# A change to a kernel

A Trainium2 kernel in Tile. Each change is traced through the code before it is run; then its result is given, and at the end why.

## The inputs

From the reference program:

~~~python
D_MODEL = 1024
BATCH = 1
SEQ = 512
DEPTH = 1
CHUNK = 64
Q_BLOCK = 128
EPS = 1e-6
N_BRANCHES = 4
BRANCH_WIDTH = D_MODEL // 4
HEADS = 4
HEAD_DIM = BRANCH_WIDTH // HEADS
D_FF = 4 * D_MODEL
DN_DK = HEAD_DIM
DN_DV = HEAD_DIM
CONV_K = 4
MLA_NOPE = HEAD_DIM
MLA_ROPE = HEAD_DIM // 2
MLA_V = HEAD_DIM
MLA_Q_LORA = D_MODEL // 4
MLA_KV_LORA = D_MODEL // 8
ROPE_THETA = 10000.0
GLA_DK = HEAD_DIM // 2
GLA_DV = HEAD_DIM
GLA_RANK = 16
GLA_TAU = 16.0
FOX_DH = HEAD_DIM
IN_SIZES = (
    HEADS * (2 * DN_DK + DN_DV), HEADS * DN_DV, HEADS, HEADS,
    MLA_Q_LORA, MLA_KV_LORA, MLA_ROPE,
    HEADS * GLA_DK, HEADS * GLA_DK, HEADS * GLA_DV, HEADS * GLA_DV, GLA_RANK,
    HEADS * FOX_DH, HEADS * FOX_DH, HEADS * FOX_DH, HEADS,
)
IN_WIDTH = sum(IN_SIZES)
kernel_name = 'hybrid_gated_parallel_mixer_block'
_drawn_inputs = setup_inputs
def setup_inputs(seed: int = 0) -> dict:
    key = jax.random.key(seed)
    ks = jax.random.split(key, 24)
    L, D, f32 = DEPTH, D_MODEL, jnp.float32
    def nrm(i, shape, scale):
        return jax.random.normal(ks[i], shape, f32) * scale
    def gain(i, shape):
        return 1.0 + 0.1 * jax.random.normal(ks[i], shape, f32)
    conv_width = HEADS * (2 * DN_DK + DN_DV)
    dt = jnp.exp(jax.random.uniform(ks[7], (L, HEADS), f32, math.log(1e-3), math.log(1e-1)))
    return {
        'x': nrm(0, (BATCH, SEQ, D), 1.0),
        'norm_mix_pre': gain(1, (L, D)),
        'norm_mix_post': gain(2, (L, D)),
        'norm_mlp_pre': gain(3, (L, D)),
        'norm_mlp_post': gain(4, (L, D)),
        'w_in': nrm(5, (L, D, IN_WIDTH), D ** -0.5),
        'dn_conv': nrm(8, (L, CONV_K, conv_width), CONV_K ** -0.5),
        'dn_a_log': jnp.log(jax.random.uniform(ks[6], (L, HEADS), f32, 1.0, 16.0)),
        'dn_dt_bias': dt + jnp.log(-jnp.expm1(-dt)),
        'dn_norm': gain(9, (L, DN_DV)),
        'mla_q_norm': gain(10, (L, MLA_Q_LORA)),
        'mla_w_q_up': nrm(11, (L, MLA_Q_LORA, HEADS * (MLA_NOPE + MLA_ROPE)), MLA_Q_LORA ** -0.5),
        'mla_kv_norm': gain(12, (L, MLA_KV_LORA)),
        'mla_w_kv_up': nrm(13, (L, MLA_KV_LORA, HEADS * (MLA_NOPE + MLA_V)), MLA_KV_LORA ** -0.5),
        'gla_w_gate_up': nrm(14, (L, GLA_RANK, HEADS * GLA_DK), GLA_RANK ** -0.5),
        'gla_gate_bias': nrm(15, (L, HEADS * GLA_DK), 0.1),
        'gla_norm': gain(16, (L, GLA_DV)),
        'fox_f_bias': jax.random.uniform(ks[17], (L, HEADS), f32, 1.0, 3.0),
        'w_branch_up': nrm(18, (L, N_BRANCHES, BRANCH_WIDTH, D), BRANCH_WIDTH ** -0.5),
        'w_gate': nrm(19, (L, N_BRANCHES, D, D), D ** -0.5),
        'b_gate': nrm(20, (L, N_BRANCHES, D), 0.1),
        'w_out': nrm(21, (L, D, D), D ** -0.5),
        'w_mlp_in': nrm(22, (L, D, D_FF), D ** -0.5),
        'w_mlp_out': nrm(23, (L, D_FF, D), D_FF ** -0.5),
    }
def setup_inputs(seed=0):
    import zlib
    import numpy as np
    out = dict(_drawn_inputs(seed))
    spreads = {}
    factors = {'mla_q_norm': 4.922,
     'mla_kv_norm': 3.642,
     'gla_gate_bias': 9.902,
     'dn_norm': 3.928,
     'gla_w_gate_up': 4.146,
     'gla_norm': 3.641,
     'fox_f_bias': 24.096}
    for name, (base, spread) in spreads.items():
        noise = np.random.default_rng([zlib.crc32(name.encode()), seed]).standard_normal(out[name].shape)
        drawn = base * np.exp(spread * noise) if base else spread * noise
        out[name] = jnp.asarray(drawn.astype(out[name].dtype))
    for name, factor in factors.items():
        out[name] = (out[name] * factor).astype(out[name].dtype)
    return out
~~~

## The kernel

This version passes the check below. Parts that the changes do not touch are left out, as marked.

~~~python
import math
from contextlib import ExitStack
import concourse.bass as bass
import concourse.tile as tile
from concourse import mybir
from concourse._compat import with_exitstack
F32 = mybir.dt.float32
F32R = mybir.dt.float32r
I32 = mybir.dt.int32
AF = mybir.ActivationFunctionType
ALU = mybir.AluOpType
AX = mybir.AxisListType
PSUM = bass.MemoryType.PSUM
P = 128
D = 1024
S = 512
KD = D // P
NT = S // P
H = 4
C = 64
NCH = S // C
DFF = 4 * D
EPS = 1e-6
NEG = -1.0e30
DN_Q, DN_Z, DN_B, DN_A = 0, 768, 1024, 1028
M_CQ, M_CKV, M_KPE = 1032, 1288, 1416
G_Q, G_K, G_V, G_G, G_LR = 1448, 1576, 1704, 1960, 2216
X_Q, X_K, X_V, X_F = 2232, 2488, 2744, 3000
_CO = {}
# ... lines 30 to 41 stand in the diff
    import numpy as np
    c = np.zeros((P, NCONST), np.float32)
    def put(name, a):
        o, w = _CO[name]
        c[:, o:o + w] = a
    i = np.arange(P)
    s, q = i[:, None], i[None, :]
    same = (s // C) == (q // C)
    put("ident", np.eye(P))
    put("maskA", np.where(same & (q > s), 0.0, NEG))
    put("maskQ", np.where(same & (q >= s), 0.0, NEG))
    put("maskF", np.where(q <= s, 0.0, NEG))
# ... lines 54 to 72 left out
    rowc = np.zeros((P, 4), np.float32)
    rowc[96:100, 0] = -1.0
    rowc[100:104, 0] = 1.0
    rowc[104:108, 0] = -1.0
    rowc[0:4, 1] = -math.log(8.0)
    rowc[:, 2] = EPS
    put("rowc", rowc)
    t = np.arange(S)
    dm = np.zeros((P, S), np.float32)
    dm[:] = (t % C != 0)[None, :]
    dm[96:100] = 1.0
    dm[104:108] = 0.0
    put("dmask", dm)
    inv = 1.0 / (np.float32(10000.0) ** (np.arange(0, 32, 2, dtype=np.float32) / np.float32(32)))
    ang = t.astype(np.float32)[None, :] * inv.astype(np.float32)[:, None]
# ... lines 88 to 113 stand in the diff
    pe, dve, act, pool, sp = nc.tensor, nc.vector, nc.scalar, nc.gpsimd, nc.sync
    dbg = dbg or {}
    def mark(name):
        if "marks" in dbg:
            dbg["marks"].append((int(nc.next_id()), name))
    def dump(name, ap):
        if name in dbg:
            sp.dma_start(out=dbg[name], in_=ap)
    const = ctx.enter_context(tc.tile_pool(name="const", bufs=1))
    wpool = ctx.enter_context(tc.tile_pool(name="wpool", bufs=1))
    big = ctx.enter_context(tc.tile_pool(name="big", bufs=1))
    small = ctx.enter_context(tc.tile_pool(name="small", bufs=1))
    psp = ctx.enter_context(tc.tile_pool(name="psp", bufs=1, space=PSUM))
    def ps_acc():
        return psp.tile([P, 512], F32, name="acc", tag="acc", bufs=3)
    def ps_sm():
        return psp.tile([P, 512], F32, name="sm", tag="sm", bufs=5)
    def big_tile(name, dt):
        return big.tile([P, KD, S], dt, name=name, tag="big", bufs=2)
    def tiny(name, cols=1):
        return small.tile([P, cols], F32, name=name, tag=f"tiny{cols}", bufs=8)
    def split(hi, lo, src, hi_src=None):
        act.copy(out=hi, in_=src)
# ... lines 137 to 143 stand in the diff
    xs = []
    for t in range(NT):
# ... lines 146 to 155 stand in the diff
    pool.dma_start(out=vrow[V_QN:V_QN + 2], in_=vr(I["mla_q_norm"][0]))
    pool.dma_start(out=vrow[V_KN:V_KN + 1], in_=I["mla_kv_norm"])
    pool.dma_start(out=vrow[V_GB:V_GB + 1], in_=I["gla_gate_bias"])
    for e in range(2):
        pool.dma_start(out=vrow[V_DN:V_DN + 1, C * e:C * e + C], in_=I["dn_norm"])
        pool.dma_start(out=vrow[V_GN:V_GN + 1, C * e:C * e + C], in_=I["gla_norm"])
    rowb = const.tile([P, 4], F32, name="rowb")
    pool.memset(rowb, 0.0)
    colv = lambda a: a.rearrange("l h -> h l")
# ... lines 165 to 182 stand in the diff
    vec = lambda r: vecs[:, r:r + 1]
    vecn = lambda r: vneg[:, r:r + 1]
    w_in = I["w_in"][0]
    def raw_tile():
        return wpool.tile([P, 1024], F32, name="raw", tag="raw", bufs=4)
    def raw_cols(w, c0):
        rv = raw_tile().rearrange("p (k c) -> p k c", k=KD)
        sp.dma_start(out=rv, in_=w.rearrange("(k p) c -> p k c", p=P)[:, :, c0:c0 + P])
        return rv
    def w_split(rv):
        hi = wpool.tile([P, 1024], F32R, name="whi", tag="whi", bufs=3)
        lo = wpool.tile([P, 1024], F32R, name="wlo", tag="wlo", bufs=3)
        shape = rv.shape
        n = 1
        for d in shape[1:]:
            n *= d
        if len(shape) == 3:
            hv = hi[:, 0:n].rearrange("p (k c) -> p k c", k=shape[1])
            lv = lo[:, 0:n].rearrange("p (k c) -> p k c", k=shape[1])
        else:
            hv, lv = hi[:, 0:n], lo[:, 0:n]
        split(hv, lv, rv)
        return hv, lv
    def stat_tiles(w, c0, ncol):
        for c in range(c0, c0 + ncol, P):
            yield w_split(raw_cols(w, c))
# ... lines 209 to 212 left out
    def proj(wt, rh, rl, sl=slice(0, S)):
        ps = ps_acc()
        hi, lo = wt
        for k in range(KD):
            mm3(ps[:, sl], hi[:, k], lo[:, k], rh[:, k, sl], rl[:, k, sl], k == 0, k == KD - 1)
        return ps
    hh = big_tile("hh", F32R)
    hl = big_tile("hl", F32R)
# ... lines 221 to 225 left out
    def transpose_norm(src, dh, dl, t, gain_row, scratch):
        ssq = tiny("ssq")
        hb = scratch.tile([P, D], F32, name="hb", tag="hb", bufs=3)
        act.activation(out=hb, in_=src, func=AF.Square, accum_out=ssq)
        r = rms_cols(ssq, D, "rstd")
        dve.tensor_scalar(out=hb, in0=src, scalar1=r, scalar2=None, op0=ALU.mult)
        for g in range(2):
            ps = ps_sm()
            for k in range(4):
                kk = g * 4 + k
                pe.transpose(out=ps[:, k * P:(k + 1) * P], in_=hb[:, kk * P:(kk + 1) * P], identity=ident)
            for k in range(4):
                kk = g * 4 + k
                ts = slice(t * P, (t + 1) * P)
                act.activation(out=dh[:, kk, ts], in_=ps[:, k * P:(k + 1) * P], func=AF.Copy, scale=vec(gain_row + kk))
# ... lines 241 to 274 stand in the diff
            rv = raw_tile().rearrange("p (k c) -> p k c", k=4)
            sp.dma_start(out=rv, in_=w_in.rearrange("(k p) c -> p k c", p=P)[:, 4 * a:4 * a + 4, c0:c0 + 256])
            ws.append(w_split(rv))
        for t in range(NT):
            ps = ps_acc()
            for k in range(KD):
                hi, lo = ws[k // 4]
                ts = slice(t * P, (t + 1) * P)
                mm3(ps[:, 0:256], hh[:, k, ts], hl[:, k, ts], hi[:, k % 4], lo[:, k % 4], k == 0, k == KD - 1)
            act.copy(out=vtok[g][:, t], in_=ps[:, 0:256])
    def silu(dst, src):
        sg = tmp("sg")
        act.activation(out=sg, in_=src, func=AF.Exp, scale=-1.0)
        act.activation(out=sg, in_=sg, func=AF.Ln, bias=1.0)
        act.activation(out=sg, in_=sg, func=AF.Exp, scale=-1.0)
        dve.tensor_tensor(out=dst, in0=src, in1=sg, op=ALU.mult)
    def softplus(dst, z, rows):
        e, l, m = tmp("sp_e")[rows], tmp("sp_l")[rows], tmp("sp_m")[rows]
        act.activation(out=e, in_=z, func=AF.Abs)
        act.activation(out=e, in_=e, func=AF.Exp, scale=-1.0)
        act.activation(out=l, in_=e, func=AF.Ln, bias=1.0)
        dve.tensor_scalar(out=m, in0=e, scalar1=-0.25, scalar2=1.0 / 3.0, op0=ALU.mult, op1=ALU.add)
        dve.tensor_tensor(out=m, in0=m, in1=e, op=ALU.mult)
        dve.scalar_tensor_tensor(out=m, in0=m, scalar=-0.5, in1=e, op0=ALU.add, op1=ALU.mult)
        dve.scalar_tensor_tensor(out=m, in0=m, scalar=1.0, in1=e, op0=ALU.add, op1=ALU.mult)
        dve.tensor_scalar(out=e, in0=e, scalar1=1.0 / 32.0, scalar2=None, op0=ALU.is_lt)
        dve.copy_predicated(out=l, mask=e.bitcast(I32), data=m)
        dve.scalar_tensor_tensor(out=dst, in0=z, scalar=0.0, in1=l, op0=ALU.max, op1=ALU.add)
    mark("dnproj")
# ... lines 304 to 318 stand in the diff
    wv = w_in.rearrange("(k p) c -> p k c", p=P)
    for dst, src, n in ((0, M_KPE, 32), (32, M_KPE + 16, 16), (48, M_KPE, 16), (64, G_LR, 16),
                        (96, X_F, 4), (100, DN_A, 4), (104, DN_B, 4)):
# ... lines 322 to 341 stand in the diff
                      in0=gch[:, :, C - 1:C].broadcast_to([32, NCH, C]), in1=gch, op=ALU.subtract)
    ps = ps_sm()
    for m in range(4):
        sq = tmp("sq")
        act.activation(out=sq, in_=qkvT[m], func=AF.Square)
        pe.matmul(out=ps[0:32], lhsT=cv("ind", 32 * m, 32 * m + 32), rhs=sq, start=m == 0, stop=m == 3)
    act.activation(out=RF[0:32], in_=ps[0:32], func=AF.Ln, bias=eps_col[0:32])
    dve.tensor_scalar(out=RF[0:32], in0=RF[0:32], scalar1=-0.5,
                      scalar2=cst[0:32, _CO["rowc"][0] + 1:_CO["rowc"][0] + 2], op0=ALU.mult, op1=ALU.add)
    act.copy(out=RS[0:32], in_=RF[0:32])
    dve.tensor_tensor(out=RS[32:64], in0=RF[0:32], in1=RS[0:32].bitcast(F32), op=ALU.subtract)
    act.copy(out=RS[R9], in_=RF[R9])
    dve.tensor_tensor(out=RS[64:96], in0=RF[R9], in1=RS[R9].bitcast(F32), op=ALU.subtract)
    dump("RF", RF)
    mark("cols")
    cols = br.tile([P, NT, 16], F32, name="cols")
    ps = ps_sm()
    for j in range(NT):
        pe.matmul(out=ps[:, 16 * j:16 * j + 16], lhsT=RF[:, j * P:(j + 1) * P], rhs=cv("selcol"),
                  start=j == 0, stop=j == NT - 1, skip_group_check=True)
    pv = ps[:, 0:16 * NT].rearrange("p (j c) -> p j c", c=16)
    dve.tensor_copy(out=cols[:, :, 0:4], in_=pv[:, :, 0:4])
    act.activation(out=cols[:, :, 4:16], in_=pv[:, :, 4:16], func=AF.Exp)
# ... lines 365 to 378 stand in the diff
            dve.scalar_tensor_tensor(out=w_[:, js], in0=ps[:, js], scalar=cols[:, j, h:h + 1], in1=cv(mask),
                                     op0=ALU.add, op1=ALU.add)
        act.activation(out=w_, in_=w_, func=AF.Exp)
        p, r = h // 2, slice(C * (h % 2), C * (h % 2) + C)
        ps2 = ps_sm()
        for j in range(NT):
            js = slice(j * P, (j + 1) * P)
            pe.matmul(out=ps2[:, js], lhsT=qkvT[2 + p][r, js], rhs=qkvT[rhs_i + p][r, js], start=j == 0,
                      stop=j == NT - 1, skip_group_check=True)
        dve.tensor_tensor(out=dst, in0=ps2, in1=w_, op=ALU.mult)
    dram = ctx.enter_context(tc.tile_pool(name="dram", bufs=1, space=bass.MemoryType.DRAM))
    d_a = dram.tile([8, 16, 16, 16], F32, name="d_a")
    d_x = dram.tile([2, 8, 16, 16, 16], F32, name="d_x")
    QK = []
    ATs = br.tile([P, H * NT, P], F32, name="ATs")
    XD = [br.tile([P, H * NT, P], F32, name=f"XD{z}") for z in range(2)]
    for z in range(2):
        pool.memset(XD[z], 0.0)
# ... lines 397 to 403 stand in the diff
    mark("inv16")
    zat = tmp("zat").rearrange("p (z s c) -> p z s c", z=2, s=16)
    za, zt = zat[:, 0], zat[:, 1]
    zx = tmp("zx").rearrange("p (z s c) -> p z s c", z=2, s=16)
    sp.dma_start(out=za, in_=d_a.rearrange("b g s c -> (b g) s c"))
    z0 = zx[:, 0]
    dve.memset(z0, 0.0)
    dve.memset(z0.rearrange("p s c -> p (s c)")[:, 0:256:17], 1.0)
    for c in range(15, 0, -1):
        w_ = 16 - c
        dve.tensor_tensor(out=zt[:, 0:c, 0:w_], in0=za[:, 0:c, c:c + 1].broadcast_to([P, c, w_]),
                          in1=z0[:, c:c + 1, c:16].broadcast_to([P, c, w_]), op=ALU.mult)
        dve.tensor_tensor(out=z0[:, 0:c, c:16], in0=z0[:, 0:c, c:16], in1=zt[:, 0:c, 0:w_], op=ALU.subtract)
    dve.tensor_copy(out=zx[:, 1], in_=z0.rearrange("p s c -> p c s"))
    sp.dma_start(out=d_x.rearrange("z b g s c -> (b g) z (s c)"), in_=zx.rearrange("p z s c -> p z (s c)"))
    for z in (1, 0):
        for b in range(8):
            bs = slice(16 * b, 16 * b + 16)
            sp.dma_start(out=XD[z][bs, :, bs], in_=d_x[z, b].rearrange("g s c -> s g c"))
# ... lines 423 to 436 stand in the diff
    kbg, vb = qkvT[2:4], qkvT[4:6]
    ktl = [slot("ktl", "ktl", 2) for _ in range(2)]
    for src, outs in ((kbg, ((kbg, 4), (ktl, 12))), (vb, ((vb, 8),))):
        for p in range(2):
            ps = ps_sm()
            for j in range(NT):
                pe.transpose(out=ps[:, j * P:(j + 1) * P], in_=src[p][:, j * P:(j + 1) * P], identity=ident)
            for lst, c0 in outs:
                dve.tensor_tensor(
                    out=lst[p].rearrange("p (j e c) -> p j e c", j=NT, e=2),
                    in0=ps.rearrange("p (j e c) -> p j e c", j=NT, e=2),
                    in1=cols[:, :, c0 + 2 * p:c0 + 2 * p + 2].unsqueeze(3).broadcast_to([P, NT, 2, C]),
                    op=ALU.mult)
    mark("horner")
    wT = []
    for h in range(H):
        x16, y = flat(XD[0], h), flat(XD[1], h)
        ps = ps_sm()
# ... lines 455 to 470 left out
        ps = ps_sm()
# ... lines 472 to 476 left out
        act.copy(out=vb[p].rearrange("p (j e c) -> p j e c", j=NT, e=2)[:, :, e],
                 in_=ps[:, 0:256].rearrange("p (j c) -> p j c", c=C))
        ps = ps_sm()
# ... lines 480 to 484 left out
        act.copy(out=wT[p][C * e:C * e + C], in_=ps[C * e:C * e + C])
    mark("recur")
    u = vb
    oT = qd
# ... lines 489 to 493 left out
    for n in range(NCH):
# ... lines 495 to 510 left out
        if n < NCH - 1:
# ... lines 512 to 515 left out
            for e in range(2):
                es = slice(C * e, C * e + C)
                for p in range(2):
                    dve.scalar_tensor_tensor(out=nxt[es, p, es], in0=cur[es, p, es], scalar=cd[es, p, n:n + 1],
                                             in1=psk[es, p * P + C * e:p * P + C * e + C], op0=ALU.mult, op1=ALU.add)
        if o == 1:
            js = slice(j * P, (j + 1) * P)
            for h in range(H):
                p, e = h // 2, h % 2
                pe.matmul(out=pso[C * e:C * e + C, p * P:(p + 1) * P], lhsT=u[p][:, j * P + C * e:j * P + C * e + C],
                          rhs=QK[h][:, js], start=False, stop=h == 3, skip_group_check=True)
            for p in range(2):
                act.copy(out=oT[p][:, js], in_=pso[:, p * P:(p + 1) * P])
# ... lines 529 to 537 stand in the diff
            act.activation(out=sq, in_=oT[p], func=AF.Square)
            ps = ps_sm()
            pe.matmul(out=ps, lhsT=cv("bd64"), rhs=sq, start=True, stop=True)
            act.activation(out=sq, in_=ps, func=AF.Ln, scale=1.0 / C, bias=eps_col)
            act.activation(out=sq, in_=sq, func=AF.Exp, scale=-0.5)
# ... lines 543 to 550 stand in the diff
            n = (j + 1) * P
            pts = []
            for e in range(2):
                ps = ps_sm()
                pe.matmul(out=ps[:, 0:n], lhsT=qT[e][0:rows, j * P:n], rhs=kT[e][0:rows, 0:n], start=True, stop=True)
                dve.tensor_tensor(out=ps[:, j * P:n], in0=ps[:, j * P:n], in1=mask, op=ALU.add)
                mx = tiny("mx")
                dve.tensor_reduce(out=mx, in_=ps[:, 0:n], axis=AX.X, op=ALU.max, negate=True)
                if scale != 1.0:
                    dve.tensor_scalar(out=mx, in0=mx, scalar1=scale, scalar2=None, op0=ALU.mult)
                pr = ap.tile([P, S], F32, name="prob", tag="prob", bufs=3)
                sm = tiny("rowsum")
                act.activation(out=pr[:, 0:n], in_=ps[:, 0:n], func=AF.Exp, bias=mx, scale=scale, accum_out=sm)
                dve.reciprocal(out=sm, in_=sm)
                dve.tensor_scalar(out=pr[:, 0:n], in0=pr[:, 0:n], scalar1=sm, scalar2=None, op0=ALU.mult)
                pst = ps_sm()
                for k in range(j + 1):
                    pe.transpose(out=pst[:, k * P:(k + 1) * P], in_=pr[:, k * P:(k + 1) * P], identity=ident)
                pt = ap.tile([P, S], F32, name="probT", tag="probT", bufs=4)
                act.copy(out=pt[:, 0:n], in_=pst[:, 0:n])
                pts.append(pt)
            psb = ps_sm()
            for e in range(2):
                for k in range(j + 1):
# ... lines 575 to 608 stand in the diff
    gB = gt_("gB")
    for n in range(NCH):
        cs = slice(C * n, C * n + C)
        dve.tensor_tensor_scan(out=gB[:, cs], data0=cv("ones", 0, C), data1=gz[:, cs], initial=0.0,
                               op0=ALU.mult, op1=ALU.add)
# ... lines 614 to 635 stand in the diff
        pe.transpose(out=ps[:, j * P:(j + 1) * P], in_=gt[:, j * P:(j + 1) * P], identity=ident)
    act.copy(out=ktg, in_=ps)
    at = []
    for h in range(H):
        hs = slice(32 * h, 32 * h + 32)
        a_ = gt_(f"gat{h}")
        pool.memset(a_, 0.0)
        ps = ps_sm()
        for j in range(NT):
            js = slice(j * P, (j + 1) * P)
            pe.matmul(out=ps[:, js], lhsT=k_in[hs, js], rhs=q_in[hs, js], start=j == 0, stop=j == NT - 1,
                      skip_group_check=True, tile_position=(32 * h, 0))
        dve.copy_predicated(out=a_.rearrange("p (j c) -> p j c", c=P),
                            mask=cv("inc").bitcast(I32).unsqueeze(1).broadcast_to([P, NT, P]),
# ... lines 650 to 653 left out
    for i in range(2):
        Sg.append(gp.tile([P, 256], F32, name=f"Sg{i}"))
    for n in range(NCH):
# ... lines 657 to 665 left out
        if n > 0:
            sm_ = gp.tile([P, 256], F32, name="Smask", tag="Smask", bufs=1)
            pool.tensor_tensor(out=sm_, in0=cur, in1=cv("bd32"), op=ALU.mult)
            for p in range(2):
                pe.matmul(out=pso[:, p * P + C * o:p * P + C * o + C], lhsT=sm_[:, p * P:(p + 1) * P],
                          rhs=q_in[:, C * n:C * n + C], start=False, stop=o == 1 and p == 1, skip_group_check=True)
        if n < NCH - 1:
            psk = ps_sm()
            pe.matmul(out=psk[:, 0:256], lhsT=ktg[rs, j * P:(j + 1) * P], rhs=vtok[0][rs, j], start=True, stop=True)
            if n == 0:
                dve.tensor_copy(out=nxt, in_=psk[:, 0:256])
            else:
                dve.scalar_tensor_tensor(out=nxt, in0=cur, scalar=cdg[:, n:n + 1], in1=psk[:, 0:256],
                                         op0=ALU.mult, op1=ALU.add)
# ... lines 680 to 696 stand in the diff
    for k in range(2):
        pool.tensor_copy(out=wq[:, k, 0:256].rearrange("p (h c) -> p h c", c=C), in_=wqv[:, k, :, 0:64])
        pool.tensor_copy(out=wq[:, k, 256:384].rearrange("p (h c) -> p h c", c=32), in_=wqv[:, k, :, 64:96])
        rot = wq[:, k, 384:512].rearrange("p (h c) -> p h c", c=32)
        pool.tensor_copy(out=rot[:, :, 0:16], in_=wqv[:, k, :, 80:96])
# ... lines 702 to 725 stand in the diff
        ps = ps_sm()
        for k in range(2):
            pe.matmul(out=ps, lhsT=wq[:, k, c0:c0 + P], rhs=cq[k], start=k == 0, stop=k == 1)
        return ps
    for p in range(2):
        ps = q_up(P * p)
        for e in range(2):
# ... lines 733 to 747 stand in the diff
        for e in range(2):
            act.copy(out=mk[2 * p + e][0:C], in_=ps[C * e:C * e + C])
    vm = mp_.tile([P, NT, 256], F32, name="vm")
    for t in range(NT):
        ps = ps_sm()
        pe.matmul(out=ps[:, 0:256], lhsT=ckv[:, t * P:(t + 1) * P], rhs=wkv[:, 1], start=True, stop=True)
        act.copy(out=vm[:, t], in_=ps[:, 0:256])
# ... lines 755 to 761 stand in the diff
    mpool = ctx.enter_context(tc.tile_pool(name="mpool", bufs=1, side="right"))
    def m_tile(name, dt):
        return mpool.tile([P, KD, S], dt, name=name, tag="mbig", bufs=2)
    mh = m_tile("mh", F32R)
    ml = m_tile("ml", F32R)
    upst = ExitStack()
    upool = upst.enter_context(tc.tile_pool(name="upool", bufs=1, side="right"))
    brh = [upool.tile([P, 2, S], F32R, name=f"brh{i}") for i in range(4)]
    brl = [upool.tile([P, 2, S], F32R, name=f"brl{i}") for i in range(4)]
    for i in range(4):
        for p in range(2):
            split(brh[i][:, p], brl[i][:, p], brT[i][:, p])
    for mp in range(KD):
        gts = {}
        for i in range(4):
# ... lines 777 to 783 stand in the diff
                gts[i, a] = g
        for a in range(1):
            m = mp
            rv = raw_tile().rearrange("p (k c) -> p k c", k=KD)
            sp.dma_start(out=rv, in_=I["w_branch_up"][0].rearrange("i (k p) c -> p (i k) c", p=P)[:, :, P * m:P * m + P])
            hi, lo = w_split(rv)
# ... lines 790 to 812 left out
    def rows_split(w, k, n):
        outs = []
# ... lines 815 to 820 left out
        ps = [[ps_acc() if 2 * t + c < 3 else ps_sm() for c in range(2)] for t in range(NT)]
# ... lines 822 to 861 left out
    for m, wt in enumerate(stat_tiles(I["w_mlp_in"][0], 0, DFF)):
# ... lines 863 to 865 left out
        ps = proj(wt, h2h, h2l)
        dst = u2[-1][:, m % 8]
# ... lines 868 to 878 left out
    def fin2(t, ps):
        post_norm(ps, gpost2, x1[:, t], x1[:, t])
        sp.dma_start(out=out[0, t * P:(t + 1) * P, :], in_=x1[:, t])
    rowproj(I["w_mlp_out"][0], DFF // P, u_split, fin2)
_INS = ['x', 'norm_mix_pre', 'norm_mix_post', 'norm_mlp_pre', 'norm_mlp_post', 'w_in', 'dn_conv', 'dn_a_log',
        'dn_dt_bias', 'dn_norm', 'mla_q_norm', 'mla_w_q_up', 'mla_kv_norm', 'mla_w_kv_up', 'gla_w_gate_up',
        'gla_gate_bias', 'gla_norm', 'fox_f_bias', 'w_branch_up', 'w_gate', 'b_gate', 'w_out', 'w_mlp_in', 'w_mlp_out']
_OUTS = [((1, 512, 1024), 'float32')]
def kernel(**inputs):
    import numpy as _np
    import concourse.bacc as _bacc
    import concourse.tile as _tile
    from concourse import mybir as _mybir
# ... lines 892 to 900 stand in the diff
    for i, (shape, dtype) in enumerate(_OUTS):
        dt = _mybir.dt.from_np(_np.dtype(dtype))
        outs.append(nc.dram_tensor(f"out_{i}_dram", shape, dt, kind="ExternalOutput").ap())
    with _tile.TileContext(nc) as tc:
        hybrid_mixer_kernel(tc, aps, outs[0])
    r = _run(nc, [arrays], core_ids=[0])
    got = tuple(r.results[0][f"out_{i}_dram"] for i in range(len(_OUTS)))
    return got[0]
~~~

## The check

Each version is built for the chip and then run in the instruction-level simulator with its race detector on. The run must end, and the outputs must be finite and agree with the reference within bounds. A version can fail by a data race, a semaphore race, a deadlock, NaN or inf, wrong values, a read of memory that it has not written, or a refusal by the build. The simulator fills memory that was never written with NaN and refuses most reads of bytes that still belong to an earlier tile. Tile gives a tile its slot at its first write; tiles of one tag take their slots in the order in which the code first writes them, while other ready work may be reordered; a deadlock over slots is found when the kernel is built.

## Change 1, to the kernel above

~~~diff
--- before.py
+++ after.py
@@ -30,12 +30,11 @@
 _n = 0
 for _name, _w in (("ident", 128), ("maskA", 128), ("maskQ", 128), ("maskF", 128), ("maskM", 128),
                   ("off16", 128), ("bd64", 128), ("ones", 128), ("inc", 128), ("bd32", 256), ("ind", 128),
-                  ("selcol", 16), ("rowc", 4), ("dmask", 512), ("cos", 512), ("sin", 512)):
+                  ("selcol", 16), ("selrow", 16), ("rowc", 4), ("dmask", 512), ("cos", 512), ("sin", 512)):
     _CO[_name] = (_n, _w)
     _n += _w
 NCONST = _n
-_SO = {"selA": 0, "selQ": 512, "selP": 1024, "selG": 1280}
-NSEL = 1536
+NKEEP = _CO["dmask"][0]
 V_CONV, V_PRE, V_MLP, V_BG, V_QN, V_KN, V_GB, V_DN, V_GN = 0, 24, 32, 40, 72, 74, 75, 76, 77
 NVEC = 78
 def constants():
@@ -88,26 +87,17 @@
     cs, sn = np.cos(ang), np.sin(ang)
     put("cos", np.tile(np.concatenate([cs, cs], 0), (4, 1)))
     put("sin", np.tile(np.concatenate([-sn, sn], 0), (4, 1)))
-    sel = np.zeros((P, NSEL), np.float32)
+    sel = np.zeros((P, 16), np.float32)
     for h in range(H):
-        a = slice(_SO["selA"] + P * h, _SO["selA"] + P * h + P)
-        b = slice(_SO["selQ"] + P * h, _SO["selQ"] + P * h + P)
         for base in (0, 32):
-            sel[base + 4 + h, a] = 1.0
-            sel[base + h, b] = 1.0
+            sel[base + 4 + h, h] = 1.0
+            sel[base + h, 4 + h] = 1.0
+            sel[base + h, 8 + h] = 1.0
         for base in (64, 96):
-            sel[base + 4 + h, a] = 1.0
-            sel[base + 8 + h, a] = 1.0
-            sel[base + 4 + h, b] = 1.0
-        p, e = h // 2, h % 2
-        a = slice(_SO["selP"] + P * p + C * e, _SO["selP"] + P * p + C * e + C)
-        b = slice(_SO["selG"] + P * p + C * e, _SO["selG"] + P * p + C * e + C)
-        for base in (0, 32):
-            sel[base + h, a] = 1.0
-        for base in (64, 96):
-            sel[base + 4 + h, a] = 1.0
-            sel[base + 4 + h, b] = 1.0
-    return c, sel
+            sel[base + 4 + h, [h, 4 + h, 8 + h, 12 + h]] = 1.0
+            sel[base + 8 + h, h] = 1.0
+    put("selrow", sel)
+    return c
 @with_exitstack
 def hybrid_mixer_kernel(ctx, tc, I, out, dbg=None):
     nc = tc.nc
@@ -137,7 +127,7 @@
         dve.tensor_tensor(out=lo, in0=src, in1=hi.bitcast(F32), op=ALU.subtract)
     act.preload_act_table_set("natural_log_exp_and_others")
     x_in = I["x"][0]
-    cst = const.tile([P, NCONST], F32, name="cst")
+    cst = const.tile([P, NKEEP], F32, name="cst")
     act.dma_start(out=cst[:, 0:128], in_=I["cst"][:, 0:128])
     pre = ExitStack()
     xpool = pre.enter_context(tc.tile_pool(name="xpool", bufs=1))
@@ -146,10 +136,12 @@
         x_t = xpool.tile([P, D], F32, name="x_t", tag="x_t", bufs=4)
         sp.dma_start(out=x_t, in_=x_in[t * P:(t + 1) * P, :])
         xs.append(x_t)
+    vpre = xpool.tile([P, P], F32, name="vpre")
     vrow = xpool.tile([P, P], F32, name="vrow")
+    pool.memset(vpre, 0.0)
     pool.memset(vrow, 0.0)
     vr = lambda a: a.rearrange("(r c) -> r c", c=P)
-    pool.dma_start(out=vrow[V_PRE:V_PRE + 8], in_=vr(I["norm_mix_pre"][0]))
+    act.dma_start(out=vpre[0:8], in_=vr(I["norm_mix_pre"][0]))
     pool.dma_start(out=vrow[V_CONV:V_CONV + 24], in_=I["dn_conv"][0].rearrange("j (m c) -> (j m) c", c=P))
     pool.dma_start(out=vrow[V_MLP:V_MLP + 8], in_=vr(I["norm_mlp_pre"][0]))
     pool.dma_start(out=vrow[V_BG:V_BG + 32], in_=I["b_gate"][0].rearrange("i (m c) -> (i m) c", c=P))
@@ -165,18 +157,24 @@
     pool.dma_start(out=rowb[96:100, 0:1], in_=colv(I["fox_f_bias"]), allow_slow_non_contiguous=True)
     pool.dma_start(out=rowb[100:104, 0:1], in_=colv(I["dn_dt_bias"]), allow_slow_non_contiguous=True)
     pool.dma_start(out=rowb[100:104, 1:2], in_=colv(I["dn_a_log"]), allow_slow_non_contiguous=True)
-    pool.dma_start(out=cst[:, 128:], in_=I["cst"][:, 128:])
+    pool.dma_start(out=cst[:, 128:], in_=I["cst"][:, 128:NKEEP])
     def cv(name, lo=0, hi=None):
         o, w = _CO[name]
         return cst[:, o + lo:o + (w if hi is None else hi)]
     ident = cv("ident")
     eps_col = cst[:, _CO["rowc"][0] + 2:_CO["rowc"][0] + 3]
     vecs = const.tile([P, P], F32, name="vecs")
+    pool.memset(vecs, 0.0)
     vneg = const.tile([P, P], F32, name="vneg")
+    def load_pre():
+        ps = ps_sm()
+        pe.transpose(out=ps[:, 0:P], in_=vpre, identity=ident)
+        dve.tensor_copy(out=vecs[:, V_PRE:V_PRE + 8], in_=ps[:, 0:8])
     def load_vecs():
         ps = ps_sm()
         pe.transpose(out=ps[:, 0:P], in_=vrow, identity=ident)
-        dve.tensor_copy(out=vecs, in_=ps[:, 0:P])
+        dve.tensor_copy(out=vecs[:, 0:V_PRE], in_=ps[:, 0:V_PRE])
+        dve.tensor_copy(out=vecs[:, V_MLP:], in_=ps[:, V_MLP:P])
         dve.tensor_scalar(out=vneg, in0=vecs, scalar1=-1.0, scalar2=None, op0=ALU.mult)
         act.activation(out=rowb[96:128, 2:3], in_=rowb[96:128, 1:2], func=AF.Exp)
         dve.tensor_scalar(out=rowb[96:128, 2:3], in0=rowb[96:128, 2:3], scalar1=-1.0, scalar2=None, op0=ALU.mult)
@@ -241,34 +239,37 @@
                 dve.scalar_tensor_tensor(out=dl[:, kk, ts], in0=ps[:, k * P:(k + 1) * P], scalar=vec(gain_row + kk),
                                          in1=dh[:, kk, ts].bitcast(F32), op0=ALU.mult, op1=ALU.subtract)
     mark("xnorm")
-    load_vecs()
+    load_pre()
     for t in range(NT):
         transpose_norm(xs[t], hh, hl, t, V_PRE, xpool)
+    load_vecs()
     dump("hh", hh.bitcast(F32))
     pre.close()
     ph1 = ExitStack()
     keep = ph1.enter_context(tc.tile_pool(name="keep", bufs=1))
     def tmp(name):
         return keep.tile([P, S], F32, name=name, tag="tmp", bufs=4)
+    prj = ExitStack()
+    prp = prj.enter_context(tc.tile_pool(name="prp", bufs=1))
+    def kslot(name, tag=None, bufs=1, dt=F32):
+        return prp.tile([P, S], dt, name=name, tag=tag or name, bufs=bufs)
     brT = [keep.tile([P, 2, S], F32, name=f"brT{i}") for i in range(4)]
-    pelr = keep.tile([P, S], F32, name="pelr")
-    kpe_r, lrT = pelr[0:32], pelr
-    fox = ExitStack()
-    fp = fox.enter_context(tc.tile_pool(name="fox", bufs=1, side="right"))
+    pelr = kslot("pelr")
     scr = ExitStack()
     br = scr.enter_context(tc.tile_pool(name="br", bufs=1))
     def slot(name, tag, bufs, dt=F32):
         return br.tile([P, S], dt, name=name, tag=tag, bufs=bufs)
-    sel = [slot("sel", "rows", 5, F32R) for _ in range(3)]
-    for i in range(3):
-        selraw = tmp("selraw")
-        pool.dma_start(out=selraw, in_=I["sel"][:, S * i:S * i + S])
-        act.copy(out=sel[i], in_=selraw)
-    def sl_sel(name, i):
-        o = _SO[name] + P * i
-        return sel[o // S][:, o % S:o % S + P]
+    def selector(kind, i):
+        o = _CO["selrow"][0] + 4 * kind
+        w = br.tile([P, P], F32R, name="selt", tag="selt", bufs=2)
+        if kind < 2:
+            act.copy(out=w, in_=cst[:, o + i:o + i + 1].broadcast_to([P, P]))
+        else:
+            act.copy(out=w.rearrange("p (e c) -> p e c", e=2),
+                     in_=cst[:, o + 2 * i:o + 2 * i + 2].unsqueeze(2).broadcast_to([P, 2, C]))
+        return w
     mark("vtok")
-    vtok = [keep.tile([P, NT, 256], F32, name="gv"), fp.tile([P, NT, 256], F32, name="xv")]
+    vtok = [prp.tile([P, NT, 256], F32, name=n) for n in ("gv", "xv")]
     for g, c0 in enumerate((G_V, X_V)):
         ws = []
         for a in range(2):
@@ -304,15 +305,14 @@
     qkvT = []
     for m, wt in enumerate(stat_tiles(w_in, DN_Q, 768)):
         ps = proj(wt, hh, hl)
-        y = tmp("conv")
+        y = slot("qkvT", "qkvT", 6)
         dve.tensor_scalar(out=y, in0=ps, scalar1=vec(V_CONV + 18 + m), scalar2=None, op0=ALU.mult)
         for j in range(3):
             sh = 3 - j
             dve.scalar_tensor_tensor(out=y[:, sh:], in0=ps[:, 0:S - sh], scalar=vec(V_CONV + 6 * j + m),
                                      in1=y[:, sh:], op0=ALU.mult, op1=ALU.add)
-        o = slot("qkvT", "qkvT", 6)
-        silu(o, y)
-        qkvT.append(o)
+        silu(y, y)
+        qkvT.append(y)
     mark("misc")
     mraw = raw_tile().rearrange("p (k c) -> p k c", k=KD)
     pool.memset(mraw, 0.0)
@@ -322,20 +322,18 @@
         pool.dma_start(out=mraw[:, :, dst:dst + n], in_=wv[:, :, src:src + n])
     misc = proj(w_split(mraw), hh, hl)
     mark("rows")
-    RF = slot("RF", "rows", 5)
-    RS = slot("RS", "rows", 5, F32R)
+    RF = slot("RF", "rows", 2)
+    RS = slot("RS", "rows", 2, F32R)
     R9 = slice(96, 128)
-    zrow = tmp("zrow")[R9]
+    zrow = slot("zrow", "wT", 2)[R9]
     dve.tensor_scalar(out=zrow, in0=misc[R9], scalar1=rowb[R9, 0:1],
                       scalar2=cst[R9, _CO["rowc"][0]:_CO["rowc"][0] + 1], op0=ALU.add, op1=ALU.mult)
-    kpe_t = tmp("kpe_t")[0:32]
-    dve.tensor_tensor(out=kpe_r, in0=misc[0:32], in1=cv("cos")[0:32], op=ALU.mult)
-    dve.tensor_tensor(out=kpe_t, in0=misc[32:64], in1=cv("sin")[32:64], op=ALU.mult)
-    dve.tensor_tensor(out=kpe_r, in0=kpe_r, in1=kpe_t, op=ALU.add)
-    act.copy(out=lrT[64:96], in_=misc[64:96])
+    act.copy(out=pelr[0:96], in_=misc[0:96])
+    dmask = slot("dmask", "wT", 2)
+    pool.dma_start(out=dmask, in_=I["cst"][:, _CO["dmask"][0]:_CO["dmask"][0] + S])
     softplus(zrow, zrow, R9)
     dve.tensor_scalar(out=zrow, in0=zrow, scalar1=rowb[R9, 2:3], scalar2=None, op0=ALU.mult)
-    dve.tensor_tensor_scan(out=RF[R9], data0=cv("dmask")[R9], data1=zrow, initial=0.0, op0=ALU.mult, op1=ALU.add)
+    dve.tensor_tensor_scan(out=RF[R9], data0=dmask[R9], data1=zrow, initial=0.0, op0=ALU.mult, op1=ALU.add)
     dve.memset(RF[64:96], 0.0)
     gch = RF[R9].rearrange("p (n c) -> p n c", c=C)
     dve.tensor_tensor(out=RF[32:64].rearrange("p (n c) -> p n c", c=C),
@@ -365,14 +363,14 @@
     cd = br.tile([P, 2, NCH], F32, name="cd")
     ps = ps_sm()
     for p in range(2):
-        pe.matmul(out=ps[:, NCH * p:NCH * p + NCH], lhsT=sl_sel("selG", p),
+        pe.matmul(out=ps[:, NCH * p:NCH * p + NCH], lhsT=selector(3, p),
                   rhs=RS.rearrange("r (n c) -> r n c", c=C)[:, :, C - 1], start=p == 0, stop=p == 1,
                   skip_group_check=True)
     act.activation(out=cd.rearrange("p a n -> p (a n)"), in_=ps[:, 0:2 * NCH], func=AF.Exp)
     mark("decayA")
-    def decay_mat(selname, h, mask, rhs_i, dst):
-        ps = ps_sm()
-        pe.matmul(out=ps, lhsT=sl_sel(selname, h), rhs=RS, start=True, stop=True)
+    def decay_mat(kind, h, mask, rhs_i, dst):
+        ps = ps_sm()
+        pe.matmul(out=ps, lhsT=selector(kind, h), rhs=RS, start=True, stop=True)
         w_ = tmp("dec")
         for j in range(NT):
             js = slice(j * P, (j + 1) * P)
@@ -397,7 +395,7 @@
     flat = lambda a, h: a[:, NT * h:NT * h + NT].rearrange("p j c -> p (j c)")
     AT = [flat(ATs, h) for h in range(H)]
     for h in range(H):
-        decay_mat("selA", h, "maskA", 2, AT[h])
+        decay_mat(0, h, "maskA", 2, AT[h])
     for b in range(8):
         bs = slice(16 * b, 16 * b + 16)
         sp.dma_start(out=d_a[b].rearrange("g s c -> s g c"), in_=ATs[bs, :, bs])
@@ -423,14 +421,14 @@
     mark("decayQ")
     for h in range(H):
         QK.append(slot("QK", "QK", 4))
-        decay_mat("selQ", h, "maskQ", 0, QK[h])
+        decay_mat(1, h, "maskQ", 0, QK[h])
         av = AT[h].rearrange("p (j c) -> p j c", c=P)
         pool.tensor_tensor(out=av, in0=av, in1=cv("off16").unsqueeze(1).broadcast_to([P, NT, P]), op=ALU.mult)
     mark("qd/tok")
     qd = qkvT[0:2]
     for p in range(2):
         ps = ps_sm()
-        pe.matmul(out=ps, lhsT=sl_sel("selP", p), rhs=RS, start=True, stop=True)
+        pe.matmul(out=ps, lhsT=selector(2, p), rhs=RS, start=True, stop=True)
         e_ = tmp("dec")
         act.activation(out=e_, in_=ps, func=AF.Exp)
         dve.tensor_tensor(out=qd[p], in0=qkvT[p], in1=e_, op=ALU.mult)
@@ -529,9 +527,9 @@
     def gate_proj(bi, zc0):
         for p, wt in enumerate(stat_tiles(w_in, zc0, 256)):
             psz = proj(wt, hh, hl)
-            z = tmp("zb")
+            z = brT[bi][:, p]
             act.copy(out=z, in_=psz)
-            silu(brT[bi][:, p], z)
+            silu(z, z)
     def head_norm(bi, gain_row, oT):
         for p in range(2):
             sq = tmp("sq")
@@ -543,8 +541,37 @@
             dve.scalar_tensor_tensor(out=sq, in0=oT[p], scalar=vec(gain_row), in1=sq, op0=ALU.mult, op1=ALU.mult)
             dve.tensor_tensor(out=brT[bi][:, p], in0=brT[bi][:, p], in1=sq, op=ALU.mult)
     mark("dnnorm")
+    mark("proj")
     gate_proj(0, DN_Z)
     head_norm(0, V_DN, oT)
+    negf = tmp("negf")
+    dve.tensor_scalar(out=negf[R9], in0=RF[R9], scalar1=-1.0, scalar2=None, op0=ALU.mult)
+    fq = [kslot(f"fq{h}") for h in range(H)]
+    fk = [kslot(f"fk{h}") for h in range(H)]
+    for h in range(H):
+        pool.memset(fq[h][64:96], 1.0)
+        pool.memset(fk[h][64:96], 1.0)
+        pool.dma_start(out=fq[h][64:65], in_=RF[96 + h:97 + h])
+        pool.dma_start(out=fk[h][65:66], in_=negf[96 + h:97 + h])
+    scr.close()
+    for p in range(2):
+        for c0, dst, sc in ((X_Q, fq, 0.125), (X_K, fk, 1.0)):
+            ps = proj(w_split(raw_cols(w_in, c0 + P * p)), hh, hl)
+            for e in range(2):
+                act.activation(out=dst[2 * p + e][0:C], in_=ps[C * e:C * e + C], func=AF.Copy, scale=sc)
+    gqk = []
+    for wt in stat_tiles(w_in, G_Q, 256):
+        ps = proj(wt, hh, hl)
+        gqk.append(kslot("gqk", "gqk", 2))
+        act.copy(out=gqk[-1], in_=ps)
+    lat = []
+    for wt in stat_tiles(w_in, M_CQ, 384):
+        ps = proj(wt, hh, hl)
+        lat.append(kslot("lat", "lat", 3))
+        act.copy(out=lat[-1], in_=ps)
+    gate_proj(2, G_G)
+    ph1b = ExitStack()
+    fp = ph1b.enter_context(tc.tile_pool(name="ph1b", bufs=1))
     mark("fox")
     def attention(ap, p, qT, kT, rows, scale, mask, vt, bi):
         for j in range(NT):
@@ -575,34 +602,17 @@
                     pe.matmul(out=psb[C * e:C * e + C, 0:P], lhsT=vt(k, 2 * p + e), rhs=pts[e][:, k * P:(k + 1) * P],
                               start=k == 0, stop=k == j)
             act.copy(out=brT[bi][:, p, j * P:n], in_=psb[:, 0:P])
-    negf = tmp("negf")
-    dve.tensor_scalar(out=negf[R9], in0=RF[R9], scalar1=-1.0, scalar2=None, op0=ALU.mult)
     for p in range(2):
-        fq = [fp.tile([P, S], F32, name="aq", tag="aq", bufs=2) for _ in range(2)]
-        fk = [fp.tile([P, S], F32, name="ak", tag="ak", bufs=2) for _ in range(2)]
-        for e in range(2):
-            h = 2 * p + e
-            pool.memset(fq[e][64:96], 1.0)
-            pool.memset(fk[e][64:96], 1.0)
-            sp.dma_start(out=fq[e][64:65], in_=RF[96 + h:97 + h])
-            sp.dma_start(out=fk[e][65:66], in_=negf[96 + h:97 + h])
-        for c0, dst, sc in ((X_Q, fq, 0.125), (X_K, fk, 1.0)):
-            ps = proj(w_split(raw_cols(w_in, c0 + P * p)), hh, hl)
-            for e in range(2):
-                act.activation(out=dst[e][0:C], in_=ps[C * e:C * e + C], func=AF.Copy, scale=sc)
-        attention(fp, p, fq, fk, 66, 1.0, cv("maskF"), lambda k, h: vtok[1][:, k, C * h:C * h + C], 3)
-    fox.close()
-    scr.close()
+        attention(fp, p, fq[2 * p:2 * p + 2], fk[2 * p:2 * p + 2], 66, 1.0, cv("maskF"), lambda k, h: vtok[1][:, k, C * h:C * h + C], 3)
     mark("gla")
-    gla = ExitStack()
-    gp = gla.enter_context(tc.tile_pool(name="gla", bufs=1, side="right"))
+    gp = fp
     def gt_(name):
         return gp.tile([P, S], F32, name=name)
     gup = gp.tile([P, P], F32, name="gup")
     pool.memset(gup[64:96], 0.0)
     act.dma_start(out=gup[64:80], in_=I["gla_w_gate_up"][0])
     ps = ps_sm()
-    pe.matmul(out=ps, lhsT=gup[64:96], rhs=lrT[64:96], start=True, stop=True)
+    pe.matmul(out=ps, lhsT=gup[64:96], rhs=pelr[64:96], start=True, stop=True)
     gz = gt_("gz")
     dve.tensor_scalar(out=gz, in0=ps, scalar1=vec(V_GB), scalar2=-1.0, op0=ALU.add, op1=ALU.mult)
     softplus(gz, gz, slice(0, P))
@@ -614,22 +624,18 @@
     gBv = gB.rearrange("p (n c) -> p n c", c=C)
     cdg = gp.tile([P, NCH], F32, name="cdg")
     act.activation(out=cdg, in_=gBv[:, :, C - 1], func=AF.Exp, scale=-1.0 / 16)
-    (gq_w, gk_w) = list(stat_tiles(w_in, G_Q, 256))
-    ps = proj(gq_w, hh, hl)
     gi = tmp("gi")
     act.activation(out=gi, in_=gB, func=AF.Exp, scale=-1.0 / 16)
-    q_in = gt_("q_in")
-    dve.scalar_tensor_tensor(out=q_in, in0=ps, scalar=32.0 ** -0.5, in1=gi, op0=ALU.mult, op1=ALU.mult)
-    ps = proj(gk_w, hh, hl)
-    ge = tmp("gi")
-    act.activation(out=ge, in_=gB, func=AF.Exp, scale=1.0 / 16)
-    k_in = gt_("k_in")
-    dve.tensor_tensor(out=k_in, in0=ps, in1=ge, op=ALU.mult)
+    q_in, k_in = gqk
+    dve.scalar_tensor_tensor(out=q_in, in0=q_in, scalar=32.0 ** -0.5, in1=gi, op0=ALU.mult, op1=ALU.mult)
     gt = gz
     dve.tensor_tensor(out=gt.rearrange("p (n c) -> p n c", c=C), in0=gBv,
                       in1=gBv[:, :, C - 1:C].broadcast_to([P, NCH, C]), op=ALU.subtract)
     act.activation(out=gt, in_=gt, func=AF.Exp, scale=1.0 / 16)
-    dve.tensor_tensor(out=gt, in0=ps, in1=gt, op=ALU.mult)
+    dve.tensor_tensor(out=gt, in0=k_in, in1=gt, op=ALU.mult)
+    ge = tmp("gi")
+    act.activation(out=ge, in_=gB, func=AF.Exp, scale=1.0 / 16)
+    dve.tensor_tensor(out=k_in, in0=k_in, in1=ge, op=ALU.mult)
     ktg = gB
     ps = ps_sm()
     for j in range(NT):
@@ -680,17 +686,21 @@
         if o == 1:
             for p in range(2):
                 act.copy(out=oG[p][:, j * P:(j + 1) * P], in_=pso[:, p * P:(p + 1) * P])
-    gate_proj(2, G_G)
     head_norm(2, V_GN, oG)
-    gla.close()
     mark("mla")
-    mla = ExitStack()
-    mp_ = mla.enter_context(tc.tile_pool(name="mla", bufs=1))
+    mp_ = fp
     def mt_(name, tag=None, bufs=1):
         return mp_.tile([P, S], F32, name=name, tag=tag or name, bufs=bufs)
-    wqr = mp_.tile([P, 2, 384], F32, name="wqr")
+    cs_raw = raw_tile()
+    pool.dma_start(out=cs_raw, in_=I["cst"][:, _CO["cos"][0]:_CO["cos"][0] + 2 * S])
+    cs_sn = [cs_raw[:, 0:S], cs_raw[:, S:2 * S]]
+    kpe_r, kpe_t = pelr[0:32], tmp("kpe_t")[0:32]
+    dve.tensor_tensor(out=kpe_r, in0=pelr[0:32], in1=cs_sn[0][0:32], op=ALU.mult)
+    dve.tensor_tensor(out=kpe_t, in0=pelr[32:64], in1=cs_sn[1][32:64], op=ALU.mult)
+    dve.tensor_tensor(out=kpe_r, in0=kpe_r, in1=kpe_t, op=ALU.add)
+    wqr = raw_tile()[:, 0:768].rearrange("p (k c) -> p k c", k=2)
     act.dma_start(out=wqr, in_=I["mla_w_q_up"][0].rearrange("(k p) c -> p k c", p=P))
-    wkvr = mt_("wkvr")
+    wkvr = raw_tile()[:, 0:512]
     act.dma_start(out=wkvr, in_=I["mla_w_kv_up"][0])
     wq = mp_.tile([P, 2, 512], F32, name="wq")
     wqv = wqr.rearrange("p k (h c) -> p k h c", c=96)
@@ -702,24 +712,20 @@
         pool.tensor_copy(out=rot[:, :, 16:32], in_=wqv[:, k, :, 64:80])
     wkv = mp_.tile([P, 2, 256], F32, name="wkv")
     pool.tensor_copy(out=wkv.rearrange("p t (h c) -> p t h c", c=C), in_=wkvr.rearrange("p (h t c) -> p t h c", t=2, c=C))
-    def latent(c0, n, gain_row):
-        outs = []
+    def latent(outs, gain_row):
+        n = len(outs)
         ps2 = ps_sm()
-        for m, wt in enumerate(stat_tiles(w_in, c0, n * P)):
-            ps = proj(wt, hh, hl)
-            c_ = mt_("lat", "lat", 3)
-            act.copy(out=c_, in_=ps)
+        for m in range(n):
             sq = tmp("sq")
-            act.activation(out=sq, in_=c_, func=AF.Square)
+            act.activation(out=sq, in_=outs[m], func=AF.Square)
             pe.matmul(out=ps2, lhsT=cv("ones"), rhs=sq, start=m == 0, stop=m == n - 1)
-            outs.append(c_)
         rs_ = tmp("dec")
         act.activation(out=rs_, in_=ps2, func=AF.Ln, scale=1.0 / (n * P), bias=eps_col)
         act.activation(out=rs_, in_=rs_, func=AF.Exp, scale=-0.5)
         for m in range(n):
             dve.scalar_tensor_tensor(out=outs[m], in0=outs[m], scalar=vec(gain_row + m), in1=rs_, op0=ALU.mult, op1=ALU.mult)
         return outs
-    cq = latent(M_CQ, 2, V_QN)
+    cq = latent(lat[0:2], V_QN)
     mq = [mt_(f"mq{h}") for h in range(H)]
     mk = [mt_(f"mk{h}") for h in range(H)]
     def q_up(c0):
@@ -733,15 +739,15 @@
             act.copy(out=mq[2 * p + e][0:C], in_=ps[C * e:C * e + C])
     pe_c = tmp("dec")
     ps = q_up(256)
-    dve.tensor_tensor(out=pe_c, in0=ps, in1=cv("cos"), op=ALU.mult)
+    dve.tensor_tensor(out=pe_c, in0=ps, in1=cs_sn[0], op=ALU.mult)
     pe_s = tmp("dec")
     ps = q_up(384)
-    dve.tensor_tensor(out=pe_s, in0=ps, in1=cv("sin"), op=ALU.mult)
+    dve.tensor_tensor(out=pe_s, in0=ps, in1=cs_sn[1], op=ALU.mult)
     for h in range(H):
         hs = slice(32 * h, 32 * h + 32)
         dve.tensor_tensor(out=mq[h][64:96], in0=pe_c[hs], in1=pe_s[hs], op=ALU.add)
         act.copy(out=mk[h][64:96], in_=kpe_r)
-    ckv = latent(M_CKV, 1, V_KN)[0]
+    ckv = latent(lat[2:3], V_KN)[0]
     for p in range(2):
         ps = ps_sm()
         pe.matmul(out=ps, lhsT=wkv[:, 0, P * p:P * p + P], rhs=ckv, start=True, stop=True)
@@ -755,7 +761,8 @@
     for p in range(2):
         attention(mp_, p, mq[2 * p:2 * p + 2], mk[2 * p:2 * p + 2], 96, 96.0 ** -0.5, cv("maskM"),
                   lambda k, h: vm[:, k, C * h:C * h + C], 1)
-    mla.close()
+    ph1b.close()
+    prj.close()
     for i in range(4):
         dump(f"brh{i}", brT[i])
     mark("merge")
@@ -777,7 +784,7 @@
             for a in range(1):
                 m = mp
                 ps = proj(w_split(raw_cols(I["w_gate"][0, i], P * m)), hh, hl)
-                g = upool.tile([P, S], F32, name="gate", tag="gate", bufs=9)
+                g = (keep if mp == 0 else upool).tile([P, S], F32, name="gate", tag="gate", bufs=4 if mp == 0 else 8)
                 act.activation(out=g, in_=ps, func=AF.Exp, scale=-1.0, bias=vecn(V_BG + 8 * i + m))
                 act.activation(out=g, in_=g, func=AF.Ln, bias=1.0)
                 act.activation(out=g, in_=g, func=AF.Exp, scale=-1.0)
@@ -892,9 +899,9 @@
     from concourse.bass_utils import run_bass_kernel_spmd as _run
     nc = _bacc.Bacc("TRN2", target_bir_lowering=False, num_devices=1)
     arrays, aps = {}, {}
-    cst, sel = constants()
-    for name in _INS + ["cst", "sel"]:
-        a = cst if name == "cst" else sel if name == "sel" else _np.ascontiguousarray(inputs[name])
+    cst = constants()
+    for name in _INS + ["cst"]:
+        a = cst if name == "cst" else _np.ascontiguousarray(inputs[name])
         arrays[f"in_{name}_dram"] = a
         aps[name] = nc.dram_tensor(f"in_{name}_dram", a.shape, _mybir.dt.from_np(a.dtype), kind="ExternalInput").ap()
     outs = []
~~~

### Trace

1. The hunks in order:
 - Constants: `selrow` (16 columns) added, `NKEEP` replaces `NSEL`, and `constants()` returns one array.
 - `cst` shrinks to `NKEEP` columns.
 - `vpre` is added, and the vector load is split into `load_pre` and `load_vecs`.
 - Pool `prp` is added, holding `pelr`, `gv` and `xv`. `selector` with tag `selt` (2 slots) replaces three `sel` tiles.
 - The conv output is built directly in its `qkvT` slot.
 - Tag `rows` goes from 5 to 2. `zrow` and `dmask` use tag `wT`. RoPE of kpe moves to the MLA part.
 - `gate_proj` works in place in `brT`.
 - All projections move ahead of fox: `fq`, `fk`, `gqk`, `lat` and `gate_proj(2, G_G)`. One pool `ph1b` serves fox, gla and mla.
 - gla works in place on `gqk`. mla takes three `raw` slots. `latent` takes ready tiles.
 - `gate` lives in `keep` (4) for mp 0, then in `upool` (8).
 - The host code drops `sel`.

2. Column range. Nine 128-wide entries give 1152. `bd32` and `ind` bring it to 1536, and `selcol`, `selrow` and `rowc` to 1572 = `NKEEP`. The DMAs fill 0:128 and 128:1572, so `rowc` and `selrow` are covered. Printed uses of `dmask`, `cos` and `sin` go through `dmask[R9]` and `cs_sn`, and no printed `cv` of the three is left.

3. Does `selrow` equal the old matrices? Take h=1.
 - Old selA had rows 5, 37, 69, 101, 73, 105. New column 1 has 5 and 37 from `base + 4 + h`, 69 and 101 from the list, and 73 and 105 from `base + 8 + h`.
 - Old selQ had 1, 33, 69, 101. New column 5 has the same rows.
 - Old selP, columns 64:128 of block 0, had 1, 33, 69, 101. New column 9 has the same.
 - Old selG had 69, 101. New column 13 has the same.
 - `selector(2, p)` reads columns 8+2p and 9+2p, each broadcast over 64. That matches `P*p + C*e`. `selector(3, p)` starts at 12+2p.
 - `w` is written as F32R by ACT, like the old `act.copy(out=sel[i]...)`. Each tile has one matmul reader, so two slots rotate freely.

4. `vecs`. `load_pre` transposes `vpre`, whose rows 0:8 hold the gains and whose other rows are zero from the memset, and writes columns 24:32. `load_vecs` writes 0:24 and 32:128. The union is all 128, so `vneg` reads written bytes. `transpose_norm` reads only `vec(V_PRE + kk)` before `load_vecs`. Both calls precede `pre.close()`, so `vpre` and `vrow` are alive. The order of memset and DMA on `vpre` comes from Tile's dependency tracking.

5. Conv. `y` is a `qkvT` slot: six tiles, six slots. The taps read `ps` shifted and `y` at the same positions as the output. `silu(y, y)` builds `sg` from `src` with the first ACT op, and the final multiply has output equal to `in0` with the same pattern. The Trainium skill warns of partially overlapping operands in 2-port modes; here the overlap is exact, and `tensor_tensor` has no 2-port mode. `gate_proj` on `z` is the same case.

6. Rows. Tag `rows` now has only `RF` and `RS`, two slots. Tag `wT` takes `zrow`, `dmask`, then the `wT` tiles of horner, whose allocation is left out. Both early tiles end at the scan, long before, so no cycle forms. The scan's SBUF inputs both start at partition 96.

7. `pelr[0:96]` is copied from `misc[0:96]`. `mraw` was zeroed, so rows 80:96 are 0 and `gup[64:96]` against `pelr[64:96]` reads written data. RoPE: `kpe_r` = rows 0:32 × cos rows 0:32, and `kpe_t` = rows 32:64 × sin rows 32:64. Each pair starts in one quadrant. The in-place write of rows 0:32 does not touch 32:64. `cs_raw` loads columns cos then sin, 1024 wide, which fits the raw tile exactly.

8. Fox rows. The four `fq` and `fk` get ones in 64:96, then `fq` row 64 = RF and `fk` row 65 = -RF, so the product gives F_q − F_k over 66 rows. The reads of `RF` and `negf` are issued before `scr.close()`. Rows 0:64 are filled by two `proj` calls per p at indices 2p+e. `attention` gets `fq[2*p:2*p+2]`, and `vtok[1]` is still in `prp`. The old region of `br` is reused by `ph1b`; its release waits on all accessors.

9. gla. The order matters: `gt` is multiplied by raw `k_in` first, and `k_in` is scaled by `ge` only after. The printed order is exactly that. `q_in` gets 32^-0.5 and `gi` once. `gqk` covers 1448:1704, that is q then k. `lat` covers 1032:1416: cq twice, then ckv at 1288. `latent(lat[0:2])` divides by 256 and `latent(lat[2:3])` by 128.

10. Could `brT[2]` be overwritten early? It is filled by `gate_proj(2, ...)` before fox. Fox writes `brT[3]` and mla `brT[1]`. `head_norm(2, ...)` multiplies it afterwards.

11. Slots. `raw` holds `cs_raw`, `wqr` and `wkvr` at once, three of four, with no other raw tile until merge. `tmp` peaks at `softplus` with three, or at `pe_c` and `pe_s` beside short ones. `negf` ends at its DMAs. `gate` at mp 0 has four tiles in four `keep` slots. Later trips have eight slots for four per trip. How they are consumed, and where `keep` closes, is left out.

12. Space, in bytes of printed tiles.
 - `cst` 6288, `rowb` 16, `vecs` and `vneg` 1024, `wpool` 40960, `big` 32768: 81056.
 - `keep`: tmp 8192, brT 16384, and gate 8192 if counted for the pool's whole life: 113824.
 - `prp`: pelr 2048, gv/xv 8192, fq/fk 16384, gqk 4096, lat 6144 = 36864: 150688.
 - `br`: selt 1024, qkvT 12288, rows 4096, wT 4096, cols and cd 320, ATs 8192, XD 16384, QK 8192, ktl 4096 = 58688: 209376.
 - Limit about 208 KiB (about 212,800), leaving about 3,400 for the recurrence states left out and for `small`.
 - Against the old layout: cst −6080, keep +2048, right side to `prp` +10240, br −5120. The net is +1088 in the worst accounting, −7104 if `gate` is not counted here.

13. `ph1b` on the same base: prob 6144, probT 8192, gup 512, gz and gB 4096, cdg 32, gat 8192, Sg 2048, Smask 1024, wq 4096, wkv 2048, mq and mk 16384, vm 4096 = 56864. Two `oG` tiles, if they are here (left out), add 4096: 60960. The total is 211648 without `small`, about 1,200 under the limit in the worst accounting, about 9,400 under otherwise. Tight, but no overflow is shown.

14. Pool nesting: `keep`, `prp`, `br` open; `br` closes; `ph1b` opens; `ph1b` then `prj` close. That is a stack. `oT` lies in `br`, and `head_norm(0, ...)` precedes `scr.close()`.

15. Weighing. No value, ordering or slot fault survives. The remaining risk is a build refusal for space in the `ph1b` or `br` phase, where hidden tiles decide. The riskiest new access is the in-place gla use of `k_in`, closed by `dve.tensor_tensor(out=gt, in0=k_in, in1=gt, op=ALU.mult)` standing before the scaling of `k_in`. The version is expected to pass.

Verdict before the run: it passes the check (chance of passing: 80 in 100).

### Result

The version passed the check.

## Why change 1 passed

A near version deadlocked:

~~~text
DeadlockException: Deadlock detected!
Tile selt_861 (needed by I-862, InstTensorCopy from kernel.py::266) is waiting for a slot of tag 'selt' (without tag= or offset=, a tile's tag is its name) of pool 'br' (bufs=2); all of that tag's slots are held by selt_844, selt_847.
Tile sp_m_800 (needed by I-804, InstTensorScalarPtr from kernel.py::297) is waiting for a slot of tag 'tmp' of pool 'keep' (bufs=4); all of that tag's slots are held by dmask_796, sp_e_798, sp_l_799, zrow_793.
[cut]
~~~

From that version to this one:

~~~diff
--- before.py
+++ after.py
@@ -306,5 +306,5 @@
     for m, wt in enumerate(stat_tiles(w_in, DN_Q, 768)):
         ps = proj(wt, hh, hl)
-        y = tmp("conv")
+        y = slot("qkvT", "qkvT", 6)
         dve.tensor_scalar(out=y, in0=ps, scalar1=vec(V_CONV + 18 + m), scalar2=None, op0=ALU.mult)
         for j in range(3):
@@ -312,7 +312,6 @@
             dve.scalar_tensor_tensor(out=y[:, sh:], in0=ps[:, 0:S - sh], scalar=vec(V_CONV + 6 * j + m),
                                      in1=y[:, sh:], op0=ALU.mult, op1=ALU.add)
-        o = slot("qkvT", "qkvT", 6)
-        silu(o, y)
-        qkvT.append(o)
+        silu(y, y)
+        qkvT.append(y)
     mark("misc")
     mraw = raw_tile().rearrange("p (k c) -> p k c", k=KD)
@@ -327,9 +326,9 @@
     RS = slot("RS", "rows", 2, F32R)
     R9 = slice(96, 128)
-    zrow = tmp("zrow")[R9]
+    zrow = slot("zrow", "wT", 2)[R9]
     dve.tensor_scalar(out=zrow, in0=misc[R9], scalar1=rowb[R9, 0:1],
                       scalar2=cst[R9, _CO["rowc"][0]:_CO["rowc"][0] + 1], op0=ALU.add, op1=ALU.mult)
     act.copy(out=pelr[0:96], in_=misc[0:96])
-    dmask = tmp("dmask")
+    dmask = slot("dmask", "wT", 2)
     pool.dma_start(out=dmask, in_=I["cst"][:, _CO["dmask"][0]:_CO["dmask"][0] + S])
     softplus(zrow, zrow, R9)
@@ -529,7 +528,7 @@
         for p, wt in enumerate(stat_tiles(w_in, zc0, 256)):
             psz = proj(wt, hh, hl)
-            z = tmp("zb")
+            z = brT[bi][:, p]
             act.copy(out=z, in_=psz)
-            silu(brT[bi][:, p], z)
+            silu(z, z)
     def head_norm(bi, gain_row, oT):
         for p in range(2):
@@ -543,7 +542,7 @@
             dve.tensor_tensor(out=brT[bi][:, p], in0=brT[bi][:, p], in1=sq, op=ALU.mult)
     mark("dnnorm")
-    head_norm(0, V_DN, oT)
     mark("proj")
     gate_proj(0, DN_Z)
+    head_norm(0, V_DN, oT)
     negf = tmp("negf")
     dve.tensor_scalar(out=negf[R9], in0=RF[R9], scalar1=-1.0, scalar2=None, op0=ALU.mult)
~~~

The place most easily broken is the decay-gate stretch under `mark("rows")`. `softplus` takes three `tmp` tiles, `sp_e`, `sp_l` and `sp_m`, and all three are live together. Tag `tmp` has `bufs=4`.

In the near version `zrow` and `dmask` were also `tmp` tiles. `softplus(zrow, zrow, R9)` still reads `zrow` in its last line, and the scan after it reads `dmask`. That makes five live tiles for four slots. The message names the four holders, `dmask_796`, `sp_e_798`, `sp_l_799` and `zrow_793`, and the waiter `sp_m_800`. None of the holders can end before `sp_m` is written.

The `selt` line of the message is likely a consequence. The two `selector(3, p)` tiles fill both slots, and their matmuls read `RS`, which needs `RF` from the scan.

This version keeps the count right with `zrow = slot("zrow", "wT", 2)[R9]` and `dmask = slot("dmask", "wT", 2)`. Only the three softplus tiles are then on `tmp`. Both `wT` tiles end at the scan, well before the horner part uses `wT`.

The deciding rule comes from the message: a tile waits while live tiles hold every slot of its tag. The near version gave no program, so nothing of it reaches a chip.

The trace in hindsight. The forecast was right. Steps 6 and 11 decided it together: `zrow` and `dmask` sit on `wT` and end at the scan, so `softplus` puts three tiles on a four-slot tag. Step 6 left the later `wT` allocation open, and step 11 the use of the `gate` tiles; both rested on left-out lines. Step 12 could not count the left-out tiles, and step 13 only assumed the two `oG` tiles, with about 3,400 and about 1,200 bytes to spare in their worst accounting. The pass settles that these slots and the space suffice in the build. It settles nothing about a chip. Step 15 ranked the in-place `k_in` update as riskiest, while the near run broke in the `tmp` count.

To carry over. When a helper with several simultaneous temporaries is called while its caller holds tiles of the same tag, add both sets and compare the sum with `bufs`. When tiles are moved to another tag, check that their last read comes before that tag's later tiles need the slots.
